# A change to a kernel

A Trainium2 kernel in Tile. Each change is traced through the code before it is run; then its result is given, and at the end why.

## The inputs

From the reference program:

~~~python
D_MODEL = 1024
BATCH = 1
SEQ = 1024
DEPTH = 1
CTX_LEN = 256
GRID_W = 64
GLA_HEADS = 4
GLA_DK = 128
GLA_DV = 256
GLA_KW = GLA_HEADS * GLA_DK
GLA_VW = GLA_HEADS * GLA_DV
GATE_RANK = 16
GATE_NORM = 16.0
CHUNK = 64
ROPE_BASE = 10000.0
POOL_WINDOWS = (2, 4, 8, 16)
POOL_GROUPS = 4
POOL_W = D_MODEL
POOL_GW = POOL_W // POOL_GROUPS
EPS = 1e-6
IN_SPLITS = (GLA_KW, GLA_KW, GLA_VW, GLA_VW, GATE_RANK, GATE_RANK, POOL_W, POOL_W, D_MODEL, D_MODEL)
D_IN = 2 * GLA_KW + 2 * GLA_VW + 2 * GATE_RANK + 2 * POOL_W + 2 * D_MODEL
HEAD_DIM = 64
ATT_W = D_MODEL // 2
NA_HEADS = ATT_W // HEAD_DIM
NA_ROWS_MAX = 8
NA_COLS = 16
NA_QCOLS = 16
SG_W = D_MODEL // 4
SG_GROUPS = 4
SG_CHUNK = 128
CV_W = D_MODEL // 4
CV_GROUPS = 4
CV_KERNEL = 31
MIX_W = ATT_W + SG_W + CV_W
N_IN = 3 * ATT_W + 2 * SG_W + 2 * CV_W
D_FF = 256 * ((8 * D_MODEL // 3 + 255) // 256)
FFN_KERNEL = 3
NEG_INF = -1e30
_drawn_inputs = setup_inputs
def setup_inputs(seed=0):
    out = dict(first_inputs(seed))
    for name, value in second_inputs(seed + 1).items():
        if name != "x":
            out[name + "_2"] = value
    return out
def setup_inputs(seed=0):
    import zlib
    import numpy as np
    out = dict(_drawn_inputs(seed))
    spreads = {}
    factors = {'b_mod': 4.782,
     'ctx_2': 3.207,
     'norm1_g_2': 5.269,
     'na_rpb_2': 7.679,
     'sg_norm_g_2': 8.0,
     'sg_norm_b_2': 23.446,
     'sg_b_2': 4.878,
     'cv_b_2': 64.0,
     'cv_norm_g_2': 57.01,
     'cv_norm_b_2': 177.796,
     'norm2_g_2': 3.541,
     'ffn_conv_b_2': 23.086}
    for name, (base, spread) in spreads.items():
        noise = np.random.default_rng([zlib.crc32(name.encode()), seed]).standard_normal(out[name].shape)
        drawn = base * np.exp(spread * noise) if base else spread * noise
        out[name] = __import__('jax').numpy.asarray(drawn.astype(out[name].dtype))
    for name, factor in factors.items():
        out[name] = (out[name] * factor).astype(out[name].dtype)
    return out
~~~

## The kernel

This version passes the check below. Parts that the changes do not touch are left out, as marked.

~~~python
from contextlib import ExitStack, contextmanager
import numpy as np
import concourse.bass as bass
import concourse.tile as tile
from concourse import mybir
F32 = mybir.dt.float32
F32R = mybir.dt.float32r
BF16 = mybir.dt.bfloat16
I32 = mybir.dt.int32
AF = mybir.ActivationFunctionType
ALU = mybir.AluOpType
AX = mybir.AxisListType
P = 128
L = 1024
LC = 256
D = 1024
KT = 8
# ... lines 18 to 34 left out
def constants():
# ... lines 36 to 44 left out
    for half, pos in ((0, t // 64), (1, t % 64)):
        ang = pos.astype(np.float32)[None, :] * freqs[:, None]
        for par in range(2):
            rows = 64 * half + 2 * np.arange(32) + par
            cs[rows] = np.cos(ang)
            sn[rows] = np.sin(ang) * (-1.0 if par == 0 else 1.0)
# ... lines 51 to 53 left out
    for gi, w in enumerate((2, 4, 8, 16)):
# ... lines 55 to 60 left out
    for n in range(7):
        hs = 1 << n
        first, blk = (i % (2 * hs)) < hs, i // (2 * hs)
        m = first[:, None] & ~first[None, :] & (blk[:, None] == blk[None, :])
# ... lines 65 to 84 left out
def layout(inp):
# ... lines 86 to 131 left out
    a["wq2"] = _btiles(w2[:, 0:512])
    a["wk2"] = _btiles(w2[:, 512:1024])
    a["wv2"] = _agroups(w2[:, 1024:1536])
    a["wsg"] = _btiles(w2[:, 1536:2048])
# ... lines 136 to 152 left out
    a["fing"] = g["final_norm_g"].reshape(1, D)
    return a
class K:
    def __init__(self, tc, A, dbg, limit=60.0):
        self.tc, self.nc, self.A, self.dbg = tc, tc.nc, A, dbg
        self.limit = limit
        self.bg = []
        self.mvb = 3
        self.tmpb = 1
    def dump(self, name, ap):
        if name in self.dbg:
            self.nc.sync.dma_start(self.dbg[name], ap)
    def wload(self, src):
# ... lines 166 to 173 stand in the diff
            nc.vector.tensor_tensor(
                out=raw.rearrange("p (k n) -> p k n", n=n), in0=raw.rearrange("p (k n) -> p k n", n=n),
                in1=mul.rearrange("p (o n) -> p o n", o=1).to_broadcast([P, 1024 // n, n]), op=ALU.mult)
# ... lines 177 to 183 stand in the diff
        whi, wlo = w
        hhi, hlo = h
        for k in range(kt) if ks is None else ks:
            s = slice(k * P, (k + 1) * P) if woff is None else slice(woff + k * 256, woff + k * 256 + P)
            for i, (ww, hh) in enumerate(((whi, hhi), (whi, hlo), (wlo, hhi))):
                st, sp = k == 0 and i == 0, k == kt - 1 and i == 2
                for n, f in enumerate(fs):
                    nc.tensor.matmul(ps[:, n * 512:(n + 1) * 512], ww[:, s], hh[:, k, f * 512:(f + 1) * 512],
                                     start=st, stop=sp)
# ... lines 193 to 208 stand in the diff
        return self.ps.tile([P, 512], F32, tag=tag, bufs=self.psb[tag], name="ps_" + tag)
    @contextmanager
    def psum(self, **bufs):
        with self.tc.tile_pool(name="ps", bufs=1, space=bass.MemoryType.PSUM, reuse_waits="tile") as p:
            self.ps, self.psb = p, bufs
            yield
    def tick(self, n=1):
        while n > 0 and self.bg:
            try:
                next(self.bg[0])
                n -= 1
            except StopIteration:
                self.bg.pop(0)
    def drain(self):
        while self.bg:
            self.tick(1)
# ... lines 225 to 231 left out
    def run(self):
        tc, nc, A = self.tc, self.nc, self.A
        es = ExitStack()
        with es:
            cp = es.enter_context(tc.tile_pool(name="cp", bufs=1))
            self.cp = cp
            self.wp = es.enter_context(tc.tile_pool(name="wp", bufs=2))
# ... lines 239 to 241 left out
            with ExitStack() as rs:
                with tc.tile_pool(name="r0", bufs=1) as r0:
                    hc = self.block1(r0, rs)
                mix = self.block2_mix(hc)
                r2 = es.enter_context(tc.tile_pool(name="r2", bufs=1, reuse_waits="tile"))
                h3 = [r2.tile([P, KT, L], F32R, tag=t, name=t) for t in ("h3hi", "h3lo")]
                es.enter_context(self.psum(mm=2, py=2, tr=2))
                first = []
# ... lines 250 to 256 stand in the diff
        t = self.cp.tile(shape, dtype, tag=name, name=name)
        self.nc.sync.dma_start(t, self.A[name])
        return t
    def consts(self):
        nc, cp, A = self.nc, self.cp, self.A
        self.neghalf = cp.tile([P, 16], F32, tag="neghalf", name="neghalf")
        nc.gpsimd.memset(self.neghalf, -0.5)
        one = cp.tile([P, 1], F32, tag="one", name="one")
        nc.gpsimd.memset(one, 1.0)
        self.ones = one.to_broadcast([P, P])
# ... lines 267 to 272 left out
        with self.tc.tile_pool(name="cv", bufs=1, side="right", reuse_waits="tile") as vp:
# ... lines 274 to 278 left out
    def start(self, ip, h, hc):
        nc, A = self.nc, self.A
        xT = ip.tile([P, KT, L], F32, tag="xT", name="xT")
        xcT = ip.tile([P, KT, LC], F32, tag="xcT", name="xcT")
        self.rows_T(ip, A["x"], 8, xT)
        mods = {}
        csr = ip.tile([P, 2, KT, 4], F32R, tag="csr", name="csr")
        cs = self.csil[:, :, 0:2]
        nc.scalar.copy(csr[:, 0, :, 0:2], cs)
        nc.vector.tensor_tensor(out=csr[:, 0, :, 2:4], in0=cs, in1=csr[:, 0, :, 0:2].bitcast(F32), op=ALU.subtract)
        nc.scalar.copy(csr[:, 1, :, 0:2], cs)
# ... lines 290 to 293 left out
        ws = [self.wunit(A["wgb"][i]) for i in range(3)]
        wlr = self.wload(A["wlr"][0])
        pms = [self.mmtile() for _ in range(3)]
        for j in range(8):
# ... lines 298 to 300 left out
            for src, (hi, lo), v in ((xT, h, 0), (xcT, hc, 1)):
                x = src[:, j, :]
                nc.vector.tensor_scalar(out=x, in0=x, scalar1=t[:, 2 + v:3 + v], scalar2=t[:, v:v + 1], op0=ALU.mult,
                                        op1=ALU.add)
                nc.scalar.copy(hi[:, j, :], x)
                nc.vector.tensor_tensor(out=lo[:, j, :], in0=x, in1=hi[:, j, :].bitcast(F32), op=ALU.subtract)
            for pm, w in zip(pms, ws):
                self.bmm(pm, w, h, ks=(j,))
        for j, pm in enumerate(pms):
            self.gate_out(ip, pm, j, self.tBd, "xin", 3)
        return wlr
    def mod_cols(self, ip, csr, j):
        nc, A = self.nc, self.A
        pr = self.atile("mod")
        for u in range(2):
            raw = ip.tile([P, 4, 256], F32, tag="modraw", bufs=3, name="modraw")
            nc.sync.dma_start(raw, A["wmod"][j, u].rearrange("p (k n) -> p k n", k=4))
            hi = ip.tile([P, 4, 256], F32R, tag="modhi", bufs=2, name="modhi")
            nc.scalar.copy(hi, raw)
            lo = ip.tile([P, 4, 256], F32R, tag="modlo", bufs=2, name="modlo")
            nc.vector.tensor_tensor(out=lo, in0=raw, in1=hi.bitcast(F32), op=ALU.subtract)
            for k in range(4):
                for i, w in enumerate((hi, lo)):
# ... lines 324 to 326 left out
        nc.scalar.copy(row, pr[0:4, 0:256])
        pc = self.atile("mod")
# ... lines 329 to 331 left out
        pv = pc[:, 0:8].rearrange("p (s h v) -> p s h v", s=2, h=2)
        nc.vector.tensor_copy(t, pv[:, :, 1, :])
        nc.vector.tensor_tensor(out=t, in0=t, in1=pv[:, :, 0, :], op=ALU.add)
# ... lines 335 to 340 left out
    def rows_T(self, ip, src, nt, dst):
        nc = self.nc
        for i in range(nt):
            xt = ip.tile([P, 1024], F32, tag="xin", bufs=3, name="xin")
            nc.sync.dma_start(xt, src[i * P:(i + 1) * P, :])
            self.normed(ip, xt, "x")
            pt = self.mmtile()
            for k in range(KT):
                nc.tensor.transpose(pt[:, k * P:(k + 1) * P], xt[:, k * P:(k + 1) * P], self.ident)
            for g in range(2):
                o = dst[:, 4 * g:4 * g + 4, i * P:(i + 1) * P]
                v = pt[:, g * 512:(g + 1) * 512].rearrange("p (k t) -> p k t", t=P)
                if g == 0:
                    nc.scalar.copy(o, v)
                else:
                    nc.vector.tensor_copy(o, v)
    def normed(self, pool, xt, tag, g=None, out=None, junk=None):
        nc = self.nc
        if junk is None:
# ... lines 360 to 363 left out
        if g is None:
            if out is None:
# ... lines 366 to 370 left out
    def to_hT(self, pool, xt, hhi, hlo, ti, mod, blocked):
        nc = self.nc
        if blocked:
            dst = lambda t: t.rearrange("p k (b t) -> p k b t", t=P)[:, :, :, 16 * ti:16 * ti + 16]
            src = lambda v: v.rearrange("p (r b c) -> p b r c", r=2, c=8)
        else:
            dst = lambda t: t[:, :, ti * P:(ti + 1) * P]
            src = lambda v: v
        dhi, dlo = dst(hhi), dst(hlo)
        for g in range(2):
            ps = self.atile("tr")
# ... lines 382 to 384 left out
            tmp = pool.tile([P, 512], F32, tag="hT_tmp", bufs=self.tmpb, name="hT_tmp")
            for i in range(4):
                k = 4 * g + i
                t, v = tmp[:, i * P:(i + 1) * P], src(ps[:, i * P:(i + 1) * P])
                if blocked:
                    t = t.rearrange("p (b r c) -> p b r c", r=2, c=8)
                if g == 0 and blocked:
                    nc.scalar.activation(t, v, AF.Identity, scale=mod[0][:, k:k + 1], bias=mod[1][:, k:k + 1])
                else:
                    nc.vector.tensor_scalar(out=t, in0=v, scalar1=mod[0][:, k:k + 1], scalar2=mod[1][:, k:k + 1],
                                            op0=ALU.mult, op1=ALU.add)
            ks = slice(4 * g, 4 * g + 4)
# ... lines 397 to 399 left out
            nc.scalar.copy(dhi[:, ks], tv)
            nc.vector.tensor_tensor(out=dlo[:, ks], in0=tv, in1=dhi[:, ks].bitcast(F32), op=ALU.subtract)
    def block1(self, r0, rs):
        tc, nc, A = self.tc, self.nc, self.A
        hhi = r0.tile([P, KT, L], F32R, tag="hhi", name="hhi")
        hlo = r0.tile([P, KT, L], F32R, tag="hlo", name="hlo")
        h = (hhi, hlo)
# ... lines 407 to 413 left out
        self.xnd, self.x2d = dt("xnd", [8, P, D]), dt("x2d", [8, P, D])
# ... lines 415 to 417 left out
        self.v2d = dt("v2d", [8, P, 10, 2, 64])
        right = lambda name, bufs=1: tc.tile_pool(name=name, bufs=bufs, side="right", reuse_waits="tile")
        with right("lrp") as lrp:
            lrs = lrp.tile([P, L + LC], F32R, tag="lrs", name="lrs")
            with right("hcp") as hp:
                hchi = hp.tile([P, KT, LC], F32R, tag="hchi", name="hchi")
                hclo = hp.tile([P, KT, LC], F32R, tag="hclo", name="hclo")
                with right("init") as ip, self.psum(mm=3, mod=2):
                    wlr = self.start(ip, h, (hchi, hclo))
                self.dump("hhi", hhi.bitcast(F32).rearrange("p k l -> p (k l)"))
                self.dump("hlo", hlo.bitcast(F32).rearrange("p k l -> p (k l)"))
# ... lines 429 to 431 left out
            with self.psum(mm=2, a=2, g=2):
                with right("fill", 2) as fp, right("gla") as gp:
# ... lines 434 to 440 left out
        uT = [r1.tile([P, KT, L], F32R, tag=t, name=t) for t in ("uhi", "ulo")]
# ... lines 442 to 448 left out
        pT = [r1.tile([P, KT, L], F32R, tag=t, name="p" + t) for t in ("uhi", "ulo")]
# ... lines 450 to 454 left out
        mT = [r0.tile([P, KT, L], F32R, tag=t, name="m" + t) for t in ("hhi", "hlo")]
        with right("mg", 2) as mg, self.psum(mm=3, a=2):
            self.mvb = 4
            self.bg = [self.mods2c(mg)]
            self.merge_phase(mg, pT, mT)
            self.drain()
        self.dump("mT", mT[0].bitcast(F32).rearrange("p k l -> p (k l)"))
        h2 = [r1.tile([P, KT, L], F32R, tag=t, name="h2" + t) for t in ("uhi", "ulo")]
        self.hcs = ExitStack()
        hp = self.hcs.enter_context(right("hc2"))
        hc = [hp.tile([P, KT, LC], F32R, tag=t, name=t) for t in ("hc2hi", "hc2lo")]
# ... lines 466 to 472 stand in the diff
        pm = self.mmtile()
        self.bmm(pm, self.wunit(self.A[w][j]), h)
        self.gate_out(fp, pm, j, dst)
    def gate_out(self, fp, pm, j, dst, tag="gs", bufs=2):
        t = fp.tile([P, L], F32, tag=tag, bufs=bufs, name="gs")
        self.nc.scalar.activation(t, pm, AF.Tanh, scale=0.5)
        self.nc.sync.dma_start(dst[j], t)
    def matvec(self, pool, src, cs, row):
# ... lines 481 to 483 left out
        for k in range(8):
            for f in range(2):
                raw = pool.tile([P, 512], F32, tag="mv_raw", bufs=self.mvb, name="mv_raw")
                nc.sync.dma_start(raw, src(k)[:, f * 512:(f + 1) * 512])
                for acc, c in zip(accs, cs):
                    a = acc[:, f * 512:(f + 1) * 512]
                    s = self.csil[:, k, c:c + 1]
                    if k == 0:
                        nc.vector.tensor_scalar(out=a, in0=raw, scalar1=s, scalar2=None, op0=ALU.mult)
                    else:
                        nc.vector.scalar_tensor_tensor(out=a, in0=raw, scalar=s, in1=a, op0=ALU.mult, op1=ALU.add)
# ... lines 495 to 502 left out
    def rowbias(self, pool):
        nc, A = self.nc, self.A
# ... lines 505 to 507 left out
        for f in range(2):
            ps = self.atile("z")
# ... lines 510 to 512 left out
    def mv_cols(self, acc, name, tag, g=None):
        nc = self.nc
        ps = self.atile(tag)
# ... lines 516 to 520 left out
        if g is None:
# ... lines 522 to 526 left out
        A = self.A
# ... lines 528 to 540 left out
    def mods2b(self, pool):
        nc = self.nc
        for i, ch in ((0, 2), (1, 5)):
            yield from self.adav(pool, ch, (2,))
            r = pool.tile([P, 512], F32, tag="mv_raw", bufs=self.mvb, name="mv_grow")
            for f in range(2):
                ps = self.atile()
                nc.tensor.matmul(ps, self.ones, self.accs[0][:, f * 512:(f + 1) * 512], start=True, stop=True)
                nc.scalar.copy(r[0:1, :], ps[0:1, :])
# ... lines 550 to 552 left out
    def mods2c(self, pool):
# ... lines 554 to 556 left out
        self.mod_s2 = (a, self.m_b2)
    def load_gate(self, i):
        g = self.cp.tile([P, D], F32, tag="grow", name="gate")
        self.nc.sync.dma_start(g, self.gated[i:i + 1, :].to_broadcast([P, D]))
        return g
    def u_phase(self, up, h, uT):
        nc, A = self.nc, self.A
# ... lines 564 to 566 left out
        for hd in range(NH):
            us = [self.wunit(A["wza"][hd, u]) for u in range(2)]
            o = up.tile([P, 8, DV], F32, tag="o", name="o")
            nc.sync.dma_start(o, self.od[hd])
            for ip in range(4):
                ts = []
                for i in (2 * ip, 2 * ip + 1):
                    pz = self.atile("z")
                    self.amm(pz[:, :DV], us, h, slice(i * P, (i + 1) * P))
# ... lines 576 to 584 left out
                self.tick(1 + ip % 2)
        self.u_out(uT, g5, *pend)
    def u_out(self, uT, g5, hd, ip, ts):
        nc = self.nc
        ptv = self.atile("t").rearrange("p (k t) -> p k t", t=256)
        for j, t in enumerate(ts):
            for k in range(2):
                nc.tensor.transpose(ptv[:, k, j * P:(j + 1) * P], t[:, k * P:(k + 1) * P], self.ident)
        s = slice(ip * 256, (ip + 1) * 256)
        for k in range(2):
            hi, lo = uT[0][:, 2 * hd + k, s], uT[1][:, 2 * hd + k, s]
            nc.scalar.activation(hi, ptv[:, k, :], AF.Copy, scale=g5[:, k:k + 1])
            nc.vector.scalar_tensor_tensor(out=lo, in0=ptv[:, k, :], scalar=g5[:, k:k + 1], in1=hi.bitcast(F32),
                                           op0=ALU.mult, op1=ALU.subtract)
    def y_phase(self, up, uT):
        nc, A = self.nc, self.A
        for j in range(8):
            pm = self.mmtile()
            self.bmm(pm, self.wunit(A["wba"][j]), uT)
# ... lines 604 to 607 left out
            self.tick(8)
    def pool_phase(self, pb, h, pT):
        nc, A = self.nc, self.A
# ... lines 611 to 616 left out
        for g in range(4):
            w = 2 << g
            if g % 2 == 0:
                wpu = self.wunit(A["wpool"][g // 2])
            dhi = pb.tile([P, 2, L], F32R, tag="dhi", bufs=1, name="dhi")
            dlo = pb.tile([P, 2, L], F32R, tag="dlo", bufs=1, name="dlo")
            for f in range(2):
                pm = self.mmtile()
                self.bmm(pm, self.wunit(A["wub"][2 * g + f]), h)
# ... lines 626 to 628 left out
                nc.scalar.copy(u[:, 8:8 + L], pm)
# ... lines 630 to 642 left out
                nc.vector.scalar_tensor_tensor(out=uu, in0=s, scalar=1.0 / w, in1=uu, op0=ALU.mult, op1=ALU.subtract)
                nc.scalar.copy(dhi[:, f, :], uu)
                nc.vector.tensor_tensor(out=dlo[:, f, :], in0=uu, in1=dhi[:, f, :].bitcast(F32), op=ALU.subtract)
                self.tick(4)
            for f in range(2):
                j = 2 * g + f
                pz = self.mmtile()
                self.bmm(pz, self.wunit(A["wzb"][j]), h)
# ... lines 651 to 653 left out
                py = self.mmtile()
                self.bmm(py, wpu, (dhi, dlo), kt=2, woff=(g % 2) * 512 + f * P)
                nc.vector.scalar_tensor_tensor(out=z, in0=py, scalar=ps5[:, j:j + 1], in1=z, op0=ALU.mult, op1=ALU.mult)
                nc.scalar.copy(pT[0][:, j, :], z)
                nc.vector.tensor_tensor(out=pT[1][:, j, :], in0=z, in1=pT[0][:, j, :].bitcast(F32), op=ALU.subtract)
                self.tick(4)
    def merge_phase(self, mg, pT, mT):
        nc, A = self.nc, self.A
        for j in range(8):
            pm = self.mmtile()
            self.bmm(pm, self.wunit(A["wbb"][j]), pT)
            t = mg.tile([P, L], F32, tag="tB", name="tB")
            nc.sync.dma_start(t, self.tBd[j])
            m = mg.tile([P, L], F32, tag="mA", name="mA")
            nc.sync.dma_start(m, self.md[j])
            nc.vector.scalar_tensor_tensor(out=t, in0=t, scalar=1.0, in1=pm, op0=ALU.add, op1=ALU.mult)
            nc.vector.tensor_tensor(out=t, in0=t, in1=m, op=ALU.add)
# ... lines 671 to 677 stand in the diff
        for hf in range(2):
            x1 = []
            for g in range(4):
                if mid and hf == 0 and g == 1:
                    mid()
                if fing is not None and hf == 0 and g == 1:
                    fin = op.tile([P, D], F32, tag="fin", name="fin")
                    nc.sync.dma_start(fin, fing.to_broadcast([P, D]))
                us = [self.wunit(w[g, u], mul=gate[:, g * 256:(g + 1) * 256]) for u in range(2)]
# ... lines 687 to 693 stand in the diff
                    s = slice(g * 256, (g + 1) * 256)
                    nc.vector.tensor_tensor(out=x1[i][:, s], in0=x1[i][:, s], in1=py[:, :256], op=ALU.add)
                    if i % 2 == 1 and pend:
                        self.out_T(op, hT, mod, fin, *pend.pop(0))
            if hf == 1:
                next(fill, None)
            for i in range(4):
                ti = hf * 4 + i
                if fin is not None:
                    self.normed(op, x1[i], "f", g=fin, junk=self.mmtile())
                nc.sync.dma_start(xdst[ti], x1[i])
                self.dump(("xn_%d" if fin is not None else "x2_%d") % ti, x1[i])
                if len(pend) == nxs:
                    self.out_T(op, hT, mod, fin, *pend.pop(0))
                xs = op.tile([P, D], F32, tag="xs", bufs=nxs, name="xs")
                self.normed(op, x1[i], "s", out=xs, junk=self.mmtile() if fin is not None else None)
                pend.append((xs, ti))
                if hf == 1:
                    next(fill, None)
        for xs, ti in pend:
            self.out_T(op, hT, mod, fin, xs, ti)
        for _ in fill:
            pass
    def out_T(self, op, hT, mod, fin, xs, ti):
        self.to_hT(op, xs, hT[0], hT[1], ti, mod, fin is not None)
    def block2_mix(self, hc):
        tc, nc, A = self.tc, self.nc, self.A
        h, r1 = self.h2, self.r1
        left = lambda name, bufs=1: tc.tile_pool(name=name, bufs=bufs, reuse_waits="tile")
        right = lambda name, bufs=1: tc.tile_pool(name=name, bufs=bufs, side="right", reuse_waits="tile")
# ... lines 724 to 730 stand in the diff
                self.tick(10)
            for j in range(2):
                for _ in self.q_proj(kp, h, j, self.mmtile()):
                    self.tick(6)
            self.drain()
        self.hcs.close()
        with right("att") as ap, self.psum(sl=2, sc=1, pt=2, po=1, m=2):
# ... lines 738 to 746 stand in the diff
                self.bg = [self.mix_load(mp, mix)]
                for _ in att:
                    self.tick(1)
                self.drain()
        self.dump("mix", mix[0].bitcast(F32).rearrange("p k l -> p (k l)"))
# ... lines 752 to 758 stand in the diff
            self.mix_split(mix, k, t)
    def ctx2(self, pool, hc):
        nc = self.nc
        for i in range(2):
            xt = pool.tile([P, D], F32, tag="fin", name="xc")
            nc.sync.dma_start(xt, self.A["ctx2"][i * P:(i + 1) * P, :])
# ... lines 765 to 785 stand in the diff
        self.bmm(pm, self.wunit(A["wk2"][j]), h, extra=(pc[:, :LC], hc[0], hc[1]))
        hi = kp.tile([P, L + LC], F32R, tag="k2h", name="k2h")
        lo = kp.tile([P, L + LC], F32R, tag="k2l", name="k2l")
        for ps, s in ((pm, slice(0, L)), (pc[:, :LC], slice(L, L + LC))):
            nc.scalar.copy(hi[:, s], ps)
            nc.vector.tensor_tensor(out=lo[:, s], in0=ps, in1=hi[:, s].bitcast(F32), op=ALU.subtract)
            self.tick(2)
        nc.sync.dma_start(self.k2h[j], hi.bitcast(F32))
# ... lines 794 to 800 stand in the diff
            lo = sp.tile([P, 512], F32R, tag="q2l", name="q2l")
            ps = self.atile("m") if pm is None else pm[:, s]
            self.bmm(ps, w, h, fs=(f,))
            nc.scalar.activation(hi, ps, AF.Copy, scale=-0.125)
            nc.vector.scalar_tensor_tensor(out=lo, in0=ps, scalar=-0.125, in1=hi.bitcast(F32), op0=ALU.mult,
                                           op1=ALU.subtract)
            nc.sync.dma_start(self.q2h[j][:, s], hi.bitcast(F32))
            nc.sync.dma_start(self.q2l[j][:, s], lo.bitcast(F32))
# ... lines 809 to 812 left out
    def row(self, pool, name, o=0, n=256):
        t = pool.tile([P, n], F32, tag=name, bufs=1, name=name)
        self.nc.sync.dma_start(t, self.A[name][:, o:o + n].to_broadcast([P, n]))
        return t
    def gelu2(self, pool, ps, out, f):
        nc = self.nc
        c0 = 0.7978845608028654
        t = pool.tile([P, 512], F32, tag="ge", name="ge")
        nc.scalar.activation(t, ps, AF.Square)
        nc.gpsimd.tensor_scalar(out=t, in0=t, scalar1=0.044715 * c0, scalar2=c0, op0=ALU.mult, op1=ALU.add)
# ... lines 823 to 825 left out
        nc.scalar.copy(self.natural(out)[:, :, 4 * f:4 * f + 4], self.natural(t, True))
    def conv_in(self, zp, h, f):
        nc, A = self.nc, self.A
# ... lines 829 to 835 left out
        self.bmm(pa, self.wunit(A["wcv"][f]), h)
        pg = self.mmtile()
        self.bmm(pg, self.wunit(A["wcv"][2 + f]), h)
# ... lines 839 to 845 left out
        nc.scalar.copy(self.natural(hv), self.natural(t, True))
# ... lines 847 to 857 left out
    def conv_taps(self, zp, f, hp, side=None):
# ... lines 859 to 863 left out
        for k in range(1, 31):
# ... lines 865 to 867 left out
            if side is not None and k % 3 == 0:
# ... lines 869 to 871 left out
    def conv_out(self, zp, f, acc):
        nc, A = self.nc, self.A
        ng, nb = [self.row(zp, n, f * P, P) for n in ("cv_norm_g", "cv_norm_b")]
        yt = zp.tile([P, 16, 64], F32, tag="yt", name="yt")
        tok = yt.rearrange("p (t g) c -> p t (g c)", g=2)
        st = zp.tile([P, 16, 6], F32, tag="cst", name="cst")
        mv = zp.tile([P, 16, 2], F32, tag="cmv", name="cmv")
        for hf in range(2):
            pt = self.atile("c")
            for i in range(4):
                t0 = (hf * 4 + i) * P
                nc.tensor.transpose(pt[:, i * P:(i + 1) * P], acc[:, t0:t0 + P], self.ident)
            nc.scalar.copy(tok[:, hf * 4:hf * 4 + 4], pt.rearrange("p (t c) -> p t c", c=P))
# ... lines 885 to 893 left out
        nc.vector.tensor_tensor(out=yt, in0=yt, in1=mv[:, :, 0:1].to_broadcast([P, 16, 64]), op=ALU.subtract)
        yield
        nc.vector.tensor_tensor(out=yt, in0=yt, in1=r.to_broadcast([P, 16, 64]), op=ALU.mult)
        yield
        bc = lambda v: v.rearrange("p (o c) -> p o c", o=1).to_broadcast([P, 8, P])
        nc.vector.tensor_tensor(out=tok, in0=tok, in1=bc(ng), op=ALU.mult)
        yield
        nc.vector.tensor_tensor(out=tok, in0=tok, in1=bc(nb), op=ALU.add)
# ... lines 902 to 906 left out
        for hf in range(2):
            pt = self.atile("c")
            for i in range(4):
                nc.tensor.transpose(pt[:, i * P:(i + 1) * P], tok[:, hf * 4 + i, :], self.ident)
            nc.scalar.activation(acc[:, hf * 512:(hf + 1) * 512], pt, AF.Copy, scale=0.5)
            yield
        nc.sync.dma_start(self.mixd[6 + f], acc)
    def spatial_gating(self, zp, h):
        nc, A = self.nc, self.A
        sgw = zp.tile([P, 4, P], F32, tag="sgw", name="sgw")
        nc.sync.dma_start(sgw, A["sgwT"].rearrange("p (g q) -> p g q", g=4))
        sgb = zp.tile([P, 2, P], F32, tag="sgb", name="sgb")
        for g in range(4):
            nc.sync.dma_start(sgb[(g % 2) * 64:(g % 2) * 64 + 64, g // 2, :], A["sgb"][g:g + 1].to_broadcast([64, P]))
# ... lines 921 to 927 stand in the diff
                self.bmm(pm, w, h, fs=(hf,))
                self.gelu2(zp, pm, vT, hf)
                yield
            for hf in range(2):
                pt = self.atile("m")
                for i in range(4):
                    t0 = (hf * 4 + i) * P
                    nc.tensor.transpose(pt[:, i * P:(i + 1) * P], vT[:, t0:t0 + P], self.ident)
                nc.scalar.copy(vt[:, hf * 4:hf * 4 + 4, f * P:(f + 1) * P], pt.rearrange("p (i c) -> p i c", c=P))
        st = zp.tile([P, 8, 6], F32, tag="sst", name="sst")
        mv = zp.tile([P, 8, 2], F32, tag="smv", name="smv")
        for i in range(8):
            nc.vector.bn_stats(out=st[:, i, :], in_=vt[:, i, :])
# ... lines 941 to 947 left out
        for i in range(8):
            v = vt[:, i, :]
            nc.vector.tensor_scalar(out=v, in0=v, scalar1=mv[:, i, 0:1], scalar2=r[2][:, i:i + 1], op0=ALU.subtract,
                                    op1=ALU.mult)
            nc.gpsimd.tensor_tensor(out=v, in0=v, in1=lng, op=ALU.mult)
            nc.gpsimd.tensor_tensor(out=v, in0=v, in1=lnb, op=ALU.add)
# ... lines 954 to 960 stand in the diff
                self.bmm(pm, w, h, fs=(hf,))
                self.gelu2(zp, pm, u, hf)
                yield
# ... lines 964 to 978 stand in the diff
                yield
    def attention(self, ap):
        nc, A = self.nc, self.A
        self.masks = {}
        for n, w in (("nm_i", 384), ("nm_0", 256), ("nm_7", 256)):
# ... lines 984 to 987 left out
        self.zeros = zero.to_broadcast([P, LC])
        steps = [(hd, bp) for hd in range(8) for bp in range(4)]
        n = len(steps)
        st = {}
        for t in range(n + 2):
            if t < n:
                hd, bp = steps[t]
                if bp == 0:
                    self.att_head(ap, hd)
                st[t] = dict(self.hs, bp=bp, hd=hd)
# ... lines 998 to 1003 left out
    def att_head(self, ap, hd):
        nc, A = self.nc, self.A
        ft, r0 = hd // 2, (hd % 2) * 64
        r1 = 64 - r0
        rows = slice(r0, r0 + 64)
# ... lines 1009 to 1013 left out
        nc.gpsimd.dma_start(qf[rows, :], self.q2h[ft, rows, :])
        nc.gpsimd.dma_start(qf[r1:r1 + 64, :], self.q2l[ft, rows, :])
        ks = ap.tile([P, L + LC], F32R, tag="ks", bufs=2, name="ks")
        for o in (0, 64):
            nc.gpsimd.dma_start(ks[o:o + 64, :], self.k2h[ft, rows, :])
        vs = ap.tile([P, 10, 2, 64], F32R, tag="vs", bufs=2, name="vs")
        nc.gpsimd.dma_start(vs, self.v2d[hd])
# ... lines 1021 to 1025 left out
        for n, w, a in (("nm_0", 16, 8), ("nm_i", 24, 0), ("nm_7", 16, 0)):
            bm[n] = ap.tile([P, 16 * w], F32, tag="b" + n, bufs=1, name="b" + n)
            v = lambda t: t.rearrange("p (g r c) -> p r g c", r=16, c=8)
            nc.vector.tensor_tensor(out=v(bm[n]), in0=v(self.masks[n]),
                                    in1=rr[:, :, a:a + w].rearrange("p r (g c) -> p r g c", c=8), op=ALU.subtract)
        self.hs = dict(ft=ft, rows=rows, kl=self.kl, qs=qs, ks=ks, vs=vs, bm=bm)
    def att_scores(self, ap, d):
        nc = self.nc
        bp, rows, qs, ks, kl = d["bp"], d["rows"], d["qs"], d["ks"], d["kl"]
        d["pr"] = []
        sc2 = self.atile("sc")
        for j in range(2):
            b = 2 * bp + j
            n = "nm_0" if b == 0 else "nm_7" if b == 7 else "nm_i"
            c0, w = (0, 16) if b == 0 else (48, 16) if b == 7 else (8 * (b - 1), 24)
            nk = 16 * w
            sc = sc2[:, j * LC:(j + 1) * LC]
            nc.tensor.matmul(sc, qs[:, b, :], ks[:, L:], start=True, stop=False)
            nc.tensor.matmul(sc, qs[rows, b, :], kl[rows, L:], start=False, stop=True)
            sl = self.atile("sl")
            kb = slice(c0 * 16, c0 * 16 + nk)
            nc.tensor.matmul(sl[:, :nk], qs[:, b, :], ks[:, kb], start=True, stop=False)
            nc.tensor.matmul(sl[:, :nk], qs[rows, b, :], kl[rows, kb], start=False, stop=True)
# ... lines 1049 to 1054 left out
            nc.scalar.activation(pr[:, :nk + LC], pr[:, :nk + LC], AF.Exp, bias=mn[:, 1:2], scale=-1.0,
# ... lines 1056 to 1059 left out
            g0 = c0 // 8 - 2 * bp
# ... lines 1061 to 1064 left out
    def att_transpose(self, ap, d):
# ... lines 1066 to 1069 left out
        for a in range(0, n, 4):
            m = min(4, n - a)
            pt = self.atile("pt")
            for i in range(m):
                nc.tensor.transpose(pt[:, i * P:(i + 1) * P], d["pr"][a + i][2], self.ident)
            hi, lo = [p[:, a:a + m, :].rearrange("p s q -> p (s q)") for p in d["pT"]]
            nc.scalar.copy(hi, pt[:, :m * P])
            nc.vector.tensor_tensor(out=lo, in0=pt[:, :m * P], in1=hi.bitcast(F32), op=ALU.subtract)
    def att_values(self, ap, d):
        nc = self.nc
        bp, rows = d["bp"], d["rows"]
        po = self.atile("po")
        keys = [x[:2] for x in d["pr"]]
        blocks = sorted({k[0] for k in keys}, key=lambda k: (sum(x[0] == k for x in keys) < 2, k))
        for n, k in enumerate(blocks):
            s0, qs = keys.index((k, min(x[1] for x in keys if x[0] == k))), [x[1] for x in keys if x[0] == k]
            w = d["vs"][:, k if k >= 8 else 2 * bp + k].rearrange("p a d -> p (a d)")
# ... lines 1087 to 1098 stand in the diff
            else:
                self.mix_split(self.mix, d["ft"], attf)
    def mix_split(self, mix, k, t):
        nc = self.nc
        hi, lo = mix[0][:, k, :], mix[1][:, k, :]
# ... lines 1104 to 1110 stand in the diff
            ws.append(self.wunit(self.A["wfu"][j]))
            first.append(self.mmtile())
        yield
        for pm, w in zip(first, ws):
            for ks in (range(4), range(4, 8)):
                self.bmm(pm, w, h, fs=(0,), ks=ks)
                yield
        for pm, w in zip(first, ws):
            self.bmm(pm[:, 512:], w, h, fs=(1,))
    def ffn(self, h, first):
        tc, nc, A = self.tc, self.nc, self.A
        with tc.tile_pool(name="fx", bufs=1, reuse_waits="tile") as fx, \
                tc.tile_pool(name="ft", bufs=1, side="right", reuse_waits="tile") as fp:
# ... lines 1124 to 1128 left out
            x2 = [fx.tile([P, D], F32, tag="x2", bufs=8, name="x2") for _ in range(8)]
            for i in range(8):
                nc.sync.dma_start(x2[i], self.x2d[i])
            def up(i):
                if first:
                    return first.pop(0)
                pm = self.mmtile()
                self.bmm(pm, self.wunit(A["wfu"][i]), h)
                return pm
            for jp in range(NFF // 2):
                gs, ds = [], []
                for j in (2 * jp, 2 * jp + 1):
# ... lines 1141 to 1144 left out
                    nc.scalar.copy(gp[:, 1:L + 1], pg)
# ... lines 1146 to 1158 left out
                    nc.scalar.copy(ghi, t)
                    nc.vector.tensor_tensor(out=glo, in0=t, in1=ghi.bitcast(F32), op=ALU.subtract)
                    gs.append((ghi, glo))
                    raw = fx.tile([P, D], F32, tag="draw", bufs=1, name="draw")
                    nc.sync.dma_start(raw, A["wfd"][j])
                    nc.vector.tensor_tensor(out=raw, in0=raw, in1=self.gate2, op=ALU.mult)
                    dhi = fx.tile([P, D], F32R, tag="dhi", bufs=3, name="dhi")
                    dlo = fx.tile([P, D], F32R, tag="dlo", bufs=3, name="dlo")
                    nc.scalar.copy(dhi, raw)
                    nc.vector.tensor_tensor(out=dlo, in0=raw, in1=dhi.bitcast(F32), op=ALU.subtract)
                    ds.append((dhi, dlo))
                for ti in range(8):
                    tok = slice(ti * P, (ti + 1) * P)
                    for f in range(2):
                        s = slice(f * 512, (f + 1) * 512)
                        po = self.atile(("py", "tr")[f])
                        for n in range(2):
                            (ghi, glo), (dhi, dlo) = gs[n], ds[n]
                            nc.tensor.matmul(po, ghi[:, tok], dhi[:, s], start=n == 0, stop=False)
                            nc.tensor.matmul(po, ghi[:, tok], dlo[:, s], start=False, stop=False)
                            nc.tensor.matmul(po, glo[:, tok], dhi[:, s], start=False, stop=n == 1)
                        nc.vector.tensor_tensor(out=x2[ti][:, s], in0=x2[ti][:, s], in1=po, op=ALU.add)
            fin = fp.tile([P, D], F32, tag="gp", bufs=2, name="fin2")
            nc.sync.dma_start(fin, A["fing2"].to_broadcast([P, D]))
            for ti in range(8):
                self.normed(fp, x2[ti], "f", g=fin)
                nc.sync.dma_start(A["out"][ti * P:(ti + 1) * P, :], x2[ti])
    def gla_proj(self, pp, h, hc, lrs, wlr):
        nc, A = self.nc, self.A
        hhi, hlo = h
        hchi, hclo = hc
        c = {}
        pm, pc = self.mmtile(), self.atile()
        self.bmm(pm, self.wunit(None, raw=wlr), h, extra=(pc[:, :LC], hchi, hclo))
# ... lines 1193 to 1195 left out
        for dst, src in ((lrs[:, :L], pm), (lrs[:, L:], pc[:, :LC])):
            nc.scalar.activation(dst, src, AF.Copy, scale=-1.0)
            for b in (32, 96):
                nc.vector.scalar_tensor_tensor(out=dst[b:b + 32, :], in0=src[b:b + 32, :], scalar=-1.0,
                                               in1=dst[b:b + 32, :].bitcast(F32), op0=ALU.mult, op1=ALU.subtract)
        for hd in range(NH):
            pm = self.mmtile()
            self.bmm(pm, self.wunit(A["wq"][hd]), h)
            nc.sync.dma_start(self.qd[hd], self.rope(pp, pm, DK ** -0.5, c))
            pm, pc = self.mmtile(), self.atile()
            self.bmm(pm, self.wunit(A["wk"][hd]), h, extra=(pc[:, :LC], hchi, hclo))
            nc.sync.dma_start(self.kd[hd], self.rope(pp, pm, 1.0, c))
            kc = pp.tile([P, LC], F32, tag="kc", bufs=2, name="kc")
            nc.scalar.copy(kc, pc[:, :LC])
            nc.sync.dma_start(self.kcd[hd], kc)
            us = [self.wunit(A["wv"][hd, u]) for u in range(2)]
            v = pp.tile([P, 10, DV], F32, tag="v", bufs=2, name="v")
            for i in range(10):
                pv = self.atile()
                if i < 8:
                    self.amm(pv[:, :DV], us, h, slice(i * P, (i + 1) * P))
                else:
                    self.amm(pv[:, :DV], us, hc, slice((i - 8) * P, (i - 7) * P))
                nc.scalar.copy(v[:, i, :], pv[:, :DV])
# ... lines 1220 to 1223 left out
        nc.scalar.activation(q, ps, AF.Copy, scale=scale)
# ... lines 1225 to 1230 left out
    def gla(self, gp, lrs, robust=False):
        tc, nc, A = self.tc, self.nc, self.A
# ... lines 1233 to 1246 left out
        nc.scalar.copy(wup, wupr)
# ... lines 1248 to 1250 left out
        for hd in range(NH):
            self.gla_head(gp, hd, c, robust)
    def gla_guard(self, lrs):
        tc, nc = self.tc, self.nc
        with tc.tile_pool(name="gg", bufs=1, side="right", reuse_waits="tile") as gg:
# ... lines 1256 to 1265 left out
            with tc.If(ok == 0):
                with tc.tile_pool(name="glr", bufs=1, side="right") as gp:
                    self.gla(gp, lrs, robust=True)
    def scores_robust(self, gp, d, amat, q, k, nb, c):
        nc = self.nc
        for lv in range(-1, 7):
# ... lines 1272 to 1275 left out
            else:
# ... lines 1277 to 1280 left out
                mid = b3[:, :, hs - 1:hs] if d == 0 else b3[:, :, hs:hs + 1]
# ... lines 1282 to 1300 left out
                    t = gp.tile([P, 4, P], F32, tag="at", bufs=1, name="at")
# ... lines 1302 to 1304 left out
        nc, A = self.nc, self.A
# ... lines 1306 to 1369 left out
                        t = gp.tile([P, 4, P], F32, tag="at", bufs=1, name="at")
# ... lines 1371 to 1403 left out
    def gla_out(self, gp, hd, ch, qe, amat, v, sf, sb):
        nc = self.nc
        s = slice(ch * P, (ch + 1) * P)
        po = self.atile()
# ... lines 1408 to 1434 left out
~~~

## The check

Each version is built for the chip and then run in the instruction-level simulator with its race detector on. The run must end, and the outputs must be finite and agree with the reference within bounds. A version can fail by a data race, a semaphore race, a deadlock, NaN or inf, wrong values, a read of memory that it has not written, or a refusal by the build. The simulator fills memory that was never written with NaN and refuses most reads of bytes that still belong to an earlier tile. Tile gives a tile its slot at its first write; tiles of one tag take their slots in the order in which the code first writes them, while other ready work may be reordered; a deadlock over slots is found when the kernel is built.

## Change 1, to the kernel above

~~~diff
--- before.py
+++ after.py
@@ -166,8 +166,9 @@
         raw = self.wp.tile([P, 1024], F32, tag="raw", bufs=2, name="w_raw")
         self.nc.sync.dma_start(raw, src)
         return raw
-    def wunit(self, src, mul=None, raw=None):
-        nc = self.nc
+    def wunit(self, src, mul=None, raw=None, eng=None):
+        nc = self.nc
+        eng = nc.vector if eng is None else eng
         raw = self.wload(src) if raw is None else raw
         if mul is not None:
             n = mul.shape[1]
@@ -177,7 +178,7 @@
         hi = self.wp.tile([P, 1024], F32R, tag="whi", bufs=3, name="w_hi")
         nc.scalar.copy(hi, raw)
         lo = self.wp.tile([P, 1024], F32R, tag="wlo", bufs=3, name="w_lo")
-        nc.vector.tensor_tensor(out=lo, in0=raw, in1=hi.bitcast(F32), op=ALU.subtract)
+        eng.tensor_tensor(out=lo, in0=raw, in1=hi.bitcast(F32), op=ALU.subtract)
         return hi, lo
     def bmm(self, ps, w, h, kt=KT, woff=None, extra=None, ks=None, fs=(0, 1)):
         nc = self.nc
@@ -193,16 +194,16 @@
                 if extra is not None:
                     pe, ehi, elo = extra
                     nc.tensor.matmul(pe, ww[:, s], (ehi, elo, ehi)[i][:, k, :], start=st, stop=sp)
-    def amm(self, ps, us, h, tok, n=256):
+    def amm(self, ps, us, h, tok, n=256, ks=range(KT)):
         nc = self.nc
         hhi, hlo = h
         per = 1024 // n
-        for k in range(KT):
+        for i, k in enumerate(ks):
             hi, lo = us[k // per]
             s = slice((k % per) * n, (k % per + 1) * n)
-            nc.tensor.matmul(ps, hhi[:, k, tok], hi[:, s], start=k == 0, stop=False)
+            nc.tensor.matmul(ps, hhi[:, k, tok], hi[:, s], start=i == 0, stop=False)
             nc.tensor.matmul(ps, hhi[:, k, tok], lo[:, s], start=False, stop=False)
-            nc.tensor.matmul(ps, hlo[:, k, tok], hi[:, s], start=False, stop=k == KT - 1)
+            nc.tensor.matmul(ps, hlo[:, k, tok], hi[:, s], start=False, stop=i == KT - 1)
     def mmtile(self):
         return self.ps.tile([P, 1024], F32, tag="mm", bufs=self.psb["mm"], name="ps_mm")
     def atile(self, tag="a"):
@@ -250,7 +251,8 @@
                 self.tmpb = 2
                 with right("op2") as op:
                     self.out_phase(op, mix, h3, A["wout2"], self.load_gate(0), lambda ti: self.xnd[ti], None,
-                                   self.x2d, self.mod_s2, nx=6, nxs=2, fill=self.ffn_first(h3, first))
+                                   self.x2d, self.mod_s2, nx=6, nxs=2, fill=self.ffn_first(h3, first),
+                                   ks=(4, 5, 6, 7, 0, 1, 2, 3))
             self.dump("h3", h3[0].bitcast(F32).rearrange("p k l -> p (k l)"))
             self.ffn(h3, first)
     def const(self, name, shape, dtype=F32):
@@ -466,7 +468,7 @@
         with right("op") as op, self.psum(mm=1, py=3, tr=3):
             self.out_phase(op, mT, h2, A["wout"], self.grow, lambda ti: A["x"][ti * P:(ti + 1) * P, :],
                            A["fing"], self.xnd, self.mod_s1, mid=lambda: self.ctx2(op, hc),
-                           fill=self.v_proj(op, hc, 8, 2, "py"))
+                           fill=self.v_ctx(hc))
         self.h2 = h2
         return hc
     def gate_spill(self, fp, w, j, h, dst):
@@ -671,7 +673,7 @@
             nc.scalar.copy(mT[0][:, j, :], t)
             nc.vector.tensor_tensor(out=mT[1][:, j, :], in0=t, in1=mT[0][:, j, :].bitcast(F32), op=ALU.subtract)
             self.tick(3)
-    def out_phase(self, op, mT, hT, w, gate, xsrc, fing, xdst, mod, nx=4, nxs=1, mid=None, fill=iter(())):
+    def out_phase(self, op, mT, hT, w, gate, xsrc, fing, xdst, mod, nx=4, nxs=1, mid=None, fill=iter(()), ks=range(KT)):
         nc, A = self.nc, self.A
         fin = None
         pend = []
@@ -687,7 +689,7 @@
                 for i in range(4):
                     ti = hf * 4 + i
                     py = self.atile("py")
-                    self.amm(py[:, :256], us, mT, slice(ti * P, (ti + 1) * P))
+                    self.amm(py[:, :256], us, mT, slice(ti * P, (ti + 1) * P), ks=ks)
                     if g == 0:
                         x1.append(op.tile([P, D], F32, tag="x1", bufs=nx, name="x1"))
                         nc.sync.dma_start(x1[i], xsrc(ti))
@@ -724,7 +726,7 @@
         with self.psum(mm=2, a=3, c=1), left("zp") as zp, left("kv2", 2) as kp:
             hps = [self.conv_in(zp, h, f) for f in range(2)]
             self.bg = [self.conv(zp, hps)]
-            for i, _ in enumerate(self.v_proj(kp, h, 0, 8)):
+            for i, _ in enumerate(self.v_proj(kp, h)):
                 self.tick(1 + i % 2)
             for j in range(4):
                 self.k_proj(kp, h, hc, j)
@@ -738,9 +740,9 @@
             att = self.attention(ap)
             with left("sgp") as sp:
                 self.bg = [self.q_bg(sp, h), self.spatial_gating(sp, h)]
-                for _ in range(24):
+                for t in range(26):
                     next(att)
-                    self.tick(1)
+                    self.tick((t + 1) * 18 // 26 - t * 18 // 26)
                 self.drain()
             mix = self.mix = [r1.tile([P, KT, L], F32R, tag=t, name="mix" + t) for t in ("uhi", "ulo")]
             with left("mixp") as mp:
@@ -752,7 +754,7 @@
         return mix
     def mix_load(self, mp, mix):
         nc = self.nc
-        for k in (0, 1, 2, 4, 5, 6, 7):
+        for k in (6, 7, 4, 5, 0, 1, 2):
             t = mp.tile([P, L], F32, tag="ml", bufs=2, name="ml")
             nc.sync.dma_start(t, self.mixd[k])
             yield
@@ -765,21 +767,37 @@
             xs = pool.tile([P, D], F32, tag="xs", name="xs")
             self.normed(pool, xt, "s", out=xs, junk=self.mmtile())
             self.to_hT(pool, xs, hc[0], hc[1], i, self.mod_c, False)
-    def v_proj(self, kp, h, i0, n, tag="a"):
+    def v_proj(self, kp, h):
         nc, A = self.nc, self.A
         for g in range(2):
             us = [self.wunit(A["wv2"][g, u]) for u in range(2)]
-            for i in range(n):
-                yield
-                pv = self.atile(tag)
+            for i in range(8):
+                pv = self.atile()
                 self.amm(pv[:, :256], us, h, slice(i * P, (i + 1) * P))
-                t = kp.tile([P, 4, 2, 64], F32R, tag="hT_tmp" if tag == "py" else "v2",
-                            bufs=1 if tag == "py" else 3, name="v2")
+                t = kp.tile([P, 4, 2, 64], F32R, tag="v2", bufs=3, name="v2")
                 ps = pv[:, :256].rearrange("p (a d) -> p a d", d=64)
                 nc.scalar.copy(t[:, :, 0, :], ps)
                 nc.vector.tensor_tensor(out=t[:, :, 1, :], in0=ps, in1=t[:, :, 0, :].bitcast(F32), op=ALU.subtract)
-                nc.sync.dma_start(self.v2d[4 * g:4 * g + 4, :, i0 + i].rearrange("a p s d -> p a (s d)"),
+                nc.sync.dma_start(self.v2d[4 * g:4 * g + 4, :, i].rearrange("a p s d -> p a (s d)"),
                                   t.rearrange("p a s d -> p a (s d)").bitcast(F32))
+                yield
+    def v_ctx(self, hc):
+        nc, A = self.nc, self.A
+        hi = None
+        for g in range(2):
+            us = [self.wunit(A["wv2"][g, u]) for u in range(2)]
+            if hi is None:
+                hi, lo = [self.wp.tile([P, 2, 2, 256], F32R, tag=t, bufs=3, name="vc" + t) for t in ("whi", "wlo")]
+            for i in range(2):
+                yield
+                pv = self.atile("py")[:, :256]
+                self.amm(pv, us, hc, slice(i * P, (i + 1) * P))
+                nc.scalar.copy(hi[:, g, i, :], pv)
+                nc.vector.tensor_tensor(out=lo[:, g, i, :], in0=pv, in1=hi[:, g, i, :].bitcast(F32), op=ALU.subtract)
+            for s, t in enumerate((hi, lo)):
+                for i in range(2):
+                    nc.sync.dma_start(self.v2d[4 * g:4 * g + 4, :, 8 + i, s].rearrange("a p d -> p a d"),
+                                      t[:, g, i, :].rearrange("p (a d) -> p a d", d=64).bitcast(F32))
     def k_proj(self, kp, h, hc, j):
         nc, A = self.nc, self.A
         pm, pc = self.mmtile(), self.atile()
@@ -794,7 +812,7 @@
         nc.sync.dma_start(self.k2l[j], lo.bitcast(F32))
     def q_proj(self, sp, h, j, pm=None):
         nc, A = self.nc, self.A
-        w = self.wunit(A["wq2"][j])
+        w = self.wunit(A["wq2"][j], eng=nc.vector if pm is not None else nc.gpsimd)
         for f in range(2):
             s = slice(f * 512, (f + 1) * 512)
             hi = sp.tile([P, 512], F32R, tag="q2h", name="q2h")
@@ -921,7 +939,7 @@
         lng, lnb = self.row(zp, "sg_norm_g"), self.row(zp, "sg_norm_b")
         vt = zp.tile([P, 8, 256], F32, tag="vt", name="vt")
         for f in range(2):
-            w = self.wunit(A["wsg"][2 + f])
+            w = self.wunit(A["wsg"][2 + f], eng=nc.gpsimd)
             vT = zp.tile([P, L], F32, tag="vT", name="vT")
             for hf in range(2):
                 pm = self.atile("m")
@@ -954,7 +972,7 @@
             if i % 4 == 3:
                 yield
         for f in range(2):
-            w = self.wunit(A["wsg"][f])
+            w = self.wunit(A["wsg"][f], eng=nc.gpsimd)
             u = zp.tile([P, L], F32, tag="vT", name="u2")
             for hf in range(2):
                 pm = self.atile("m")
@@ -964,15 +982,15 @@
             bias = sgb[:, f, :].rearrange("p (o t) -> p o t", o=1)
             for hf in range(2):
                 tt = zp.tile([P, 512], F32, tag="sgt", name="sgt")
-                for g in range(2):
-                    pq = self.atile("m")
-                    for i in range(4):
-                        nc.tensor.matmul(pq[:, i * P:(i + 1) * P], vt[:, hf * 4 + i, f * P:(f + 1) * P],
+                pq = self.atile("m")
+                for i in range(4):
+                    for g in range(2):
+                        c0 = f * P + g * 64
+                        nc.tensor.matmul(pq[g * 64:g * 64 + 64, i * P:(i + 1) * P], vt[:, hf * 4 + i, c0:c0 + 64],
                                          sgw[:, 2 * f + g, :], start=True, stop=True)
-                    rows = slice(g * 64, g * 64 + 64)
-                    nc.vector.tensor_tensor(out=tt[rows, :].rearrange("p (i t) -> p i t", t=P),
-                                            in0=pq[rows, :].rearrange("p (i t) -> p i t", t=P),
-                                            in1=bias[rows].to_broadcast([64, 4, P]), op=ALU.add)
+                nc.vector.tensor_tensor(out=tt.rearrange("p (i t) -> p i t", t=P),
+                                        in0=pq.rearrange("p (i t) -> p i t", t=P),
+                                        in1=bias.to_broadcast([P, 4, P]), op=ALU.add)
                 s = slice(hf * 512, (hf + 1) * 512)
                 nc.vector.scalar_tensor_tensor(out=tt, in0=tt, scalar=0.5, in1=u[:, s], op0=ALU.mult, op1=ALU.mult)
                 nc.sync.dma_start(self.mixd[4 + f][:, s], tt)
@@ -1087,12 +1105,14 @@
             for i in range(2):
                 nc.tensor.matmul(po[:, qs[0] * P:(qs[-1] + 1) * P], w, d["pT"][i][:, s0:s0 + len(qs), :],
                                  start=n == 0 and i == 0, stop=n == len(blocks) - 1 and i == 1)
-        t = ap.tile([64, 256], F32, tag="pvt", bufs=2, name="pvt")
-        nc.scalar.copy(t, po[64:128, :256])
-        if d["hd"] % 2 == 0 and bp == 0:
-            self.attf = ap.tile([P, L], F32, tag="attf", bufs=1, name="attf")
-        attf = self.attf
-        nc.vector.tensor_tensor(out=attf[rows, bp * 256:(bp + 1) * 256], in0=po[0:64, :256], in1=t, op=ALU.add)
+        if bp == 0:
+            self.atth = ap.tile([P, L], F32, tag="atth", bufs=1, name="atth")
+            if d["hd"] % 2 == 0:
+                self.attf = ap.tile([P, L], F32, tag="attf", bufs=1, name="attf")
+        attf, atth = self.attf, self.atth
+        nc.scalar.copy(atth[:, bp * 256:(bp + 1) * 256], po[:, :256])
+        if bp == 3:
+            nc.vector.tensor_tensor(out=attf[rows, :], in0=atth[0:64, :], in1=atth[64:128, :], op=ALU.add)
         if d["hd"] % 2 == 1 and bp == 3:
             if d["hd"] < 7:
                 nc.sync.dma_start(self.mixd[d["ft"]], attf)
@@ -1104,7 +1124,7 @@
         if k < 4:
             hi, lo, t = self.natural(hi), self.natural(lo), self.natural(t, True)
         nc.scalar.copy(hi, t)
-        nc.vector.tensor_tensor(out=lo, in0=t, in1=hi.bitcast(F32), op=ALU.subtract)
+        (nc.gpsimd if k != 3 else nc.vector).tensor_tensor(out=lo, in0=t, in1=hi.bitcast(F32), op=ALU.subtract)
     def ffn_first(self, h, first):
         ws = []
         for j in (0, NFF):
~~~

### Trace

1. Hunks in order.
 - `wunit`: gains `eng`; only the engine of the `lo` subtract changes.
 - `amm`: gains `ks`; start and stop now follow the position `i`.
 - block 2 `out_phase`: passes `ks=(4,5,6,7,0,1,2,3)`.
 - block 1 `out_phase`: fill becomes `v_ctx(hc)`.
 - attention driver: 26 trips with 18 ticks; `mix_load` gets a new order.
 - `v_proj`: yields at the end. `v_ctx` is new, with tags `whi`/`wlo` and rows 8 and 9 of `v2d`.
 - `q_proj` and both `wsg` loads: GpSimd subtract.
 - spatial gating: one `m` bank, filled by 64-partition matmuls.
 - `att_values`: `pvt` removed, `atth` [128,1024] added, and one add per head.
 - `mix_split`: GpSimd subtract unless k is 3.

2. `eng.tensor_tensor(out=lo, in0=raw, in1=hi.bitcast(F32), ...)`. Can GpSimd read all of these? `raw`, `hi` and `lo` come from `self.wp`, an SBUF pool opened without the PSUM space, and all start at partition 0. No PSUM operand is involved. `q_proj` picks GpSimd only when `pm is None`, and that choice reaches the weights, not `ps`. The PSUM subtract stays `nc.vector.scalar_tensor_tensor`. Legal.

3. `amm` with ks=(4,...,3): `per` is 4. Trip i=0 has k=4, `us[1]`, columns 0..255, start true. Trip i=4 has k=0, `us[0]`. Trip i=7 has k=3, `us[0]`, columns 768..1023, and the last matmul has stop true because `i == KT - 1`. Eight distinct k, one start, one stop. With the default `range(KT)`, i equals k. The sum differs only in order.

4. `v_ctx` slots, three per tag. For g=0 the two `wunit` calls first write two `whi` slots. The third is first written by `nc.scalar.copy(hi[:, 0, 0, :], pv)`. For g=1 two more units need the first two slots, released once the amm of i=0 and i=1 at g=0 has read them. Do those reads depend on anything later? No: they need `hc`, written in `ctx2` at `hf == 0 and g == 1`, and a `py` bank. The third slot is freed by the closing DMAs, which need only the g=1 amm. No cycle. Size is 2*2*256 = 1024 elements, the size of the tag.

5. `v_ctx` data. The destination `v2d[4g:4g+4, :, 8+i, s]` is [4,128,64], turned to p a d, [128,4,64]. The source `t[:, g, i, :]` is [128,256], seen as [128,4,64]. Index s=0 takes hi and s=1 takes lo, as `v_proj` does with `t[:, :, 0, :]` and `t[:, :, 1, :]`. Rows 8 and 9 are each written for all eight heads. There are four yields; the first `next(fill)` plus four more reach the end, and `for _ in fill` closes any remainder. Every byte is written before `att_head` reads `v2d[hd]`.

6. Attention driver. Cumulative ticks after trip t are (t+1)*18//26: 0 after t=0, 9 after t=12, 18 after t=25. Does `q2h[2]` exist when head 4 starts at t=16? Eleven ticks have been spent by then. `q_bg` heads the list, but its body and the yields inside `q_proj` are left out. Two yields per projection, which is what a count of 18 suggests beside the 14 printed yields of `spatial_gating`, would finish both by tick 4 or 5. Head 6 starts at t=24, after 16 ticks. Nothing printed contradicts the order.

7. `mix_load` order 6,7,4,5,0,1,2. Rows 4 and 5 of `mixd` come from `spatial_gating`, drained before; 6 and 7 come from `conv_out`, drained earlier still. Row 2 is written after head 5, bp 3, which is step 23. The loop bound `n + 2` points to values two trips behind scores, so trip 25. Row 2 is now read last, well after that. `self.mix` is assigned after trip 25, and only head 7 uses it.

8. Spatial gating matmul: stationary `vt[:, hf*4+i, c0:c0+64]` is [128,64], moving is [128,128], output `pq[g*64:g*64+64, i*P:(i+1)*P]`. For f=1, g=1, c0 is 192, so output partitions 64..127 carry channels 192..255, and those are the rows kept before. Eight matmuls each use start=True in one bank. Does one clear another's sum? The Trainium skill's PSUM page says first_mm clears bits, not data, and each of these groups is a single matmul, so nothing accumulates later. The start partitions 0 and 64 are column-tile positions, and all use the whole K of 128, hence no different row tiles. The four columns by two halves cover the bank. The add reads `pq` from PSUM and `bias` from SBUF at partition 0: legal.

9. `mix_split`: hi, lo and t are SBUF tiles, and for k=3 `attf` stays on the vector engine. GpSimd sees the same views that the vector engine took. The body of `natural` is left out, so its dims stay unjudged.

10. `att_values` slots. `atth` is taken at bp 0 of every head, bufs=1. The bp trips write columns 0..255, 256..511, 512..767, 768..1023, partitions 0..127, from `po[:, :256]`. Full coverage precedes the read at bp 3. The next head's first copy follows that read through the slot release. `attf` is taken on even heads; head 0 writes rows 0..63, head 1 writes 64..127, and then the DMA reads it. Values are hi half plus lo half, as before. Space grows by 4096 - 2*1024 = 2048 bytes; the pool's total cannot be formed from the printed lines.

11. The operands of the new add: `out=attf[rows, :], in0=atth[0:64, :], in1=atth[64:128, :]`. Where do the two inputs live? `atth` comes from `ap`, opened by `right("att")`, an SBUF pool. Both inputs are SBUF tensors, starting at partitions 0 and 64, quadrants 0 and 2. The removed form had in0 in PSUM (`po[0:64, :256]`) and in1 `t`, an SBUF tile at partition 0, so only one SBUF input. The Trainium skill's "VectorE: DVE Perf Modes" page states that the compiler back end compares the start partitions of the SBUF inputs of `tensor_tensor` and refuses it when they differ (NCC_IBIR297). Here 0 and 64 differ on every head.

12. Could Tile's ordering make it acceptable? Tile makes later vector instructions that could hang with such an instruction wait for it. That closes the hang, not the back end's comparison. Nothing in the diff moves the second half to partition 0.

13. Weighing. Slots, DRAM order, accumulation and GpSimd operands close on printed lines; `q_bg` and `natural` rest on left-out bodies. The `atth` add breaks a stated operand rule with certainty, and it does so before any simulation. The forecast is that the build refuses the kernel at that `tensor_tensor`. The remaining doubt is whether this build applies the start-partition check, since Tile handles such instructions; without it the version would likely pass.

Verdict before the run: the build refuses it (chance of passing: 27 in 100).

### Result

The version passed the check.

## Why change 1 passed

A near version was refused by the build:

~~~text
AssertionError: tensor_tensor: in0 and in1 cannot both be in PSUM; an instruction reads at most one non-scalar input from PSUM (copy one to SBUF first)
  line 246, in run: mix = self.block2_mix(hc)
  line 744, in block2_mix: next(att)
  line 1018, in attention: self.att_values(ap, st.pop(t - 2))
  line 1111, in att_values: nc.vector.tensor_tensor(out=attf[rows, bp * 256:(bp + 1) * 256], in0=po[0:64, :256], in1=po[64:128, :256],
~~~

From that version to this one:

~~~diff
--- before.py
+++ after.py
@@ -1106,9 +1106,12 @@
                 nc.tensor.matmul(po[:, qs[0] * P:(qs[-1] + 1) * P], w, d["pT"][i][:, s0:s0 + len(qs), :],
                                  start=n == 0 and i == 0, stop=n == len(blocks) - 1 and i == 1)
-        if d["hd"] % 2 == 0 and bp == 0:
-            self.attf = ap.tile([P, L], F32, tag="attf", bufs=1, name="attf")
-        attf = self.attf
-        nc.vector.tensor_tensor(out=attf[rows, bp * 256:(bp + 1) * 256], in0=po[0:64, :256], in1=po[64:128, :256],
-                                op=ALU.add)
+        if bp == 0:
+            self.atth = ap.tile([P, L], F32, tag="atth", bufs=1, name="atth")
+            if d["hd"] % 2 == 0:
+                self.attf = ap.tile([P, L], F32, tag="attf", bufs=1, name="attf")
+        attf, atth = self.attf, self.atth
+        nc.scalar.copy(atth[:, bp * 256:(bp + 1) * 256], po[:, :256])
+        if bp == 3:
+            nc.vector.tensor_tensor(out=attf[rows, :], in0=atth[0:64, :], in1=atth[64:128, :], op=ALU.add)
         if d["hd"] % 2 == 1 and bp == 3:
             if d["hd"] < 7:
~~~

The place most likely to break was the sum of the two halves of `po`, rows 0 to 63 and 64 to 127. The near version added them in one instruction with `in0=po[0:64, :256], in1=po[64:128, :256]`, and the build stopped it: "in0 and in1 cannot both be in PSUM". The PSUM page gives the same limit: a VectorE instruction may take at most one tensor input from PSUM, and a second one is read as zeros.

`nc.scalar.copy(atth[:, bp * 256:(bp + 1) * 256], po[:, :256])` keeps this version right. It moves both halves to SBUF, so the add names no PSUM operand. Four trips, bp 0 to 3, fill columns 0 to 1023 before `if bp == 3` lets the add read them.

The new add takes SBUF inputs starting at partitions 0 and 64, different quadrants. This build and the simulator accepted that. The VectorE page says the compiler back end refuses such a `tensor_tensor` (NCC_IBIR297), while the Tile notes say only that later instructions which could hang with it are made to wait. The pass does not settle what a chip would do; not run.

The trace in hindsight. Step 13 went wrong; what steps 11 and 12 state is true. Step 11 quoted `in0=atth[0:64, :], in1=atth[64:128, :]` and step 13 made "breaks a stated operand rule with certainty" a refusal by this check. The page ascribes the comparison to the compiler back end; that this build would refuse this add by it was assumed. Step 12 cited Tile's wait for such instructions, which shows that Tile expects to build them, and then set it aside. The back end's refusal should have remained a doubt, not the forecast.

Step 11 did note that the removed add had one PSUM and one SBUF input, but never stated the limit of one PSUM tensor input, which decides the near version. Step 6 rested partly on a guess at yields in left-out lines; the pass is consistent with it. The cross-quadrant operand is in the passing version.

To carry over. When two halves of a PSUM tile are summed on VectorE, check that at most one tensor input is in PSUM; if both are copied to SBUF, weigh differing start quadrants as a chip risk; this build did not refuse them here.
